# A change to a kernel

A Trainium2 kernel in raw Bass. Each change is traced through the code before it is run; then its result is given, and at the end why.

## The inputs

From the reference program:

~~~python
D_MODEL = 1024
BATCH = 1
SEQ = 1024
DEPTH = 1
DEC_BATCH = 8
DEC_SEQ = 1
PAST_LEN = 8192
PAGE_SIZE = 128
D_MIX = 2 * D_MODEL
D_SSD = D_MIX // 2
SSD_HEAD_DIM = 64
SSD_HEADS = D_SSD // SSD_HEAD_DIM
SSD_STATE = 128
SSD_GROUPS = 2
CONV_K = 4
SSD_CONV_DIM = D_SSD + 2 * SSD_GROUPS * SSD_STATE
D_MLSTM = D_MIX - D_SSD
MLSTM_HEADS = 4
MLSTM_DK = D_MLSTM // MLSTM_HEADS
MLSTM_DV = D_MLSTM // MLSTM_HEADS
CHUNK = 128
PEER_HEADS = 8
PEER_NKEYS = 128
PEER_EXPERTS = PEER_NKEYS * PEER_NKEYS
PEER_DKEY = 256
PEER_TOPK = 16
PEER_BLOCK = 256
ALPHA = (2.0 * DEPTH) ** 0.25
BETA = (8.0 * DEPTH) ** -0.25
LN_EPS = 1e-5
IN_SPLITS = (D_SSD, SSD_CONV_DIM, SSD_HEADS, D_MLSTM, D_MLSTM, D_MLSTM, MLSTM_HEADS, MLSTM_HEADS)
IN_COLS = sum(IN_SPLITS)
kernel_name = 'hybrid_ssd_mlstm_peer_step'
~~~

The reference program's inputs, by name, type and shape:

~~~text
x_prompt: float32 [1, 1024, 1024]
x_sample: float32 [8, 1, 1024]
state_ssd: float32 [1, 8, 16, 64, 128]
state_ssd_conv: float32 [1, 8, 3, 1536]
state_mlstm_c: float32 [1, 8, 4, 256, 256]
state_mlstm_n: float32 [1, 8, 4, 256]
state_mlstm_m: float32 [1, 8, 4]
state_mlstm_conv: float32 [1, 8, 3, 1024]
w_in: float32 [1, 1024, 5656]
conv_ssd_w: float32 [1, 4, 1536]
conv_ssd_b: float32 [1, 1536]
dt_bias: float32 [1, 16]
a_log: float32 [1, 16]
d_skip: float32 [1, 16]
ssd_norm_g: float32 [1, 1024]
conv_m_w: float32 [1, 4, 1024]
conv_m_b: float32 [1, 1024]
w_mq: float32 [1, 4, 256, 256]
w_mk: float32 [1, 4, 256, 256]
b_igate: float32 [1, 4]
b_fgate: float32 [1, 4]
mlstm_norm_g: float32 [1, 4, 256]
w_out: float32 [1, 2048, 1024]
ln1_g: float32 [1, 1024]
ln1_b: float32 [1, 1024]
peer_wq: float32 [1, 1024, 2048]
peer_keys: float32 [1, 8, 2, 128, 128]
peer_u: float32 [1, 16384, 1024]
peer_v: float32 [1, 16384, 1024]
ln2_g: float32 [1, 1024]
ln2_b: float32 [1, 1024]
~~~

## The kernel

This version passes the check below. Parts that the changes do not touch are left out, as marked.

~~~python
import concourse.bass as bass
from concourse import mybir
from concourse.alu_op_type import AluOpType as ALU
from contextlib import ExitStack
import numpy as np
P = 128
D = 1024
KD = D // P
SEQ = 1024
CH = 128
NCH = SEQ // CH
NSMP = 8
# ... lines 13 to 19 left out
PH, NK, TOPK = 8, 128, 16
# ... lines 21 to 32 left out
class Chain:
# ... lines 34 to 39 left out
    def link_plain(self, ins):
        self.link(ins)
        self.eng.sem_inc(self.plain, 1)
# ... lines 43 to 56 left out
def build(nc, a, o):
# ... lines 58 to 70 left out
    with top:
# ... lines 72 to 79 left out
        PB = top.enter_context(nc.psum_tensor("PB", [P, 8, 512], f32))
        ident = top.enter_context(nc.sbuf_tensor("ident", [P, P], f32))
# ... lines 82 to 84 left out
        with ExitStack() as ctx:
            def sb(name, shape, dt=f32):
                return ctx.enter_context(nc.sbuf_tensor(name, shape, dt))
            with ExitStack() as early:
                def sbe(name, shape):
                    return early.enter_context(nc.sbuf_tensor(name, shape, f32))
# ... lines 91 to 95 left out
            wtk0 = [sb(f"wtk{part}0", [P, KD, TW], f32r) for part in "hl"]
            wtr = sb("wtr", [P, KD, TW])
            cv = [sb(f"cv{i}", [P, NTOK]) for i in range(2)]
            with ExitStack() as tok:
                def sbt(name, shape, dt=f32):
                    return tok.enter_context(nc.sbuf_tensor(name, shape, dt))
                wtk1 = [sbt(f"wtk{part}1", [P, KD, TW], f32r) for part in "hl"]
# ... lines 103 to 105 left out
            wch = [[sb(f"wch{part}{i}", [P, KD, P], f32r) for part in "hl"] for i in range(2)]
# ... lines 107 to 165 left out
            with nc.Block() as block:
# ... lines 167 to 226 left out
                def _(pe):
# ... lines 228 to 230 left out
                    def row_terms(k, low):
                        for part in range(3):
                            for u, (x, w) in enumerate(terms((xh, xl), wrp)):
                                if (u == 2) == low:
                                    last = nc.tensor.matmul(PB[:, 5 + part, 0:TN], w[:, k, :], x[:, k, part * TN:(part + 1) * TN],
# ... lines 236 to 245 left out
                    for i in steps(pe, NCT // 2):
                        for q in range(2):
# ... lines 248 to 251 left out
                            for part in range(3):
                                for k in range(KD):
                                    for u, (x, w) in enumerate(terms((xh, xl), wch[q])):
                                        last = nc.tensor.matmul(PB[:, 3 * q + part, 0:TN], w[:, k, :], x[:, k, part * TN:(part + 1) * TN],
# ... lines 256 to 291 left out
                def _(act):
# ... lines 293 to 351 left out
                    for i, func in enumerate((ACT.Silu, ACT.Copy, ACT.Sigmoid)):
                        for u in range(18):
# ... lines 354 to 360 left out
                            else:
# ... lines 362 to 365 left out
                                act.sem_inc(s_te[b], 1)
# ... lines 367 to 381 left out
                def _(pool):
                    nc.gpsimd.memset(ident[:, :], 0.0).then_inc(s_id0, 1)
                    pool.wait_ge(s_id0, 1)
                    nc.gpsimd.affine_select(out=ident[:, :], in_=ident[:, :], compare_op=ALU.not_equal, fill=1.0,
                                            base=0, pattern=[[-1, P]], channel_multiplier=1).then_inc(s_id, 1)
                    pool.wait_ge(s_id, 1)
                    def split(parts, src, half, done, n):
                        pool.sem_inc(s_go, 1)
# ... lines 390 to 477 left out
        s_wo = [nc.alloc_semaphore(name=f"w_out{n}") for n in range(4)]
        with ExitStack() as late:
            wo = late.enter_context(nc.sbuf_tensor("wo", [P, 16, D], f32))
            mt0 = late.enter_context(nc.sbuf_tensor("mt0", [P, 12, CH], f32))
        with ExitStack() as ctx:
            build_scan(nc, a, o, ctx, sem, PB, ident, two, wo, s_wo, s_pre, pre, mt0, cht_d, chs_d, tok_d, rows_d, rows_s_d, bc_d, mixt_d)
# ... lines 484 to 488 left out
def build_scan(nc, a, o, ctx, sem, PB, ident, two, wo, s_wo, s_pre, pre, mt0, cht_d, chs_d, tok_d, rows_d, rows_s_d, bc_d, mixt_d):
# ... lines 490 to 492 left out
    V, S, G, T = nc.vector, nc.scalar, nc.gpsimd, nc.tensor
    B = NSMP
    def sb(name, shape, dt=f32):
        return ctx.enter_context(nc.sbuf_tensor(name, shape, dt))
# ... lines 497 to 543 left out
    s = {n: sem("scan_" + n) for n in (
# ... lines 545 to 547 left out
        "outs stored passed pad mt0").split()}
    ss = {n: sem("smp_" + n) for n in (
        "ld zo bct bcc bcd qk qkc exp arg nst cur decay outer st_new red c_new summed num numc num_out num_in den end").split()}
# ... lines 551 to 556 left out
        V.tensor_tensor_reduce(out=sq[0:r, :], in0=y, in1=y, scale=1.0 / D, scalar=EPS,
                               op0=ALU.mult, op1=ALU.add, accum_out=rs[0:r, 0:1])
# ... lines 559 to 591 left out
    def mix_transposes(pe, r, n):
        pe.wait_ge(s["dve_mix"], n + 1)
        for j in range(16):
            last = T.transpose(PB[:, 4 + j // 4, (j % 4) * CH:(j % 4) * CH + r], mix[0:r, j * P:(j + 1) * P], ident[0:r, 0:r])
# ... lines 596 to 618 left out
    with nc.Block() as block:
        @block.sync
        def _(sp):
            for i, q in pairs():
# ... lines 623 to 627 left out
                if i == 0:
                    sp.wait_ge(s_pre, 64)
                    sp.sem_inc(s["rb"], 16)
                    sp.sem_inc(s["ch"], 16)
                    sp.sem_inc(s["wqk"], 32)
# ... lines 633 to 665 left out
                sp.sem_inc(s["passed"], 1)
# ... lines 667 to 695 left out
        def _(pe):
            def sample_start():
                pe.wait_ge(ss["ld"], 16 * 9)
                for g in range(4):
                    last = T.transpose(PB[0:B, 6, g * P:(g + 1) * P], chs[:, BT0 + g, :], ident[:, :])
# ... lines 701 to 717 left out
            for i, q in pairs():
                free(pe, s["dve_c1"], i)
                pe.wait_ge(s["rows"], 16 * (i + 1))
                pe.sem_inc(s["passed"], 1)
                T.transpose(PB[:, 2, 256:256 + NROW], rows[:, :], ident[0:NROW, 0:NROW])
                pe.wait_ge(s["ch"], 16 * (i + 1))
                for g in range(NG):
                    T.transpose(PB[:, 2, g * NST:(g + 1) * NST], cht[:, BT0 + g, :], ident[:, :])
                for g in range(NG):
                    T.matmul(PB[:, 3, g * CH:(g + 1) * CH], cht[:, BT0 + g, :], cht[:, CT0 + g, :], start=True, stop=True)
                for j in range(8):
                    last = T.transpose(two(0)[:, j * P:(j + 1) * P], cht[:, j, :], ident[:, :])
# ... lines 730 to 743 left out
                pe.sem_inc(s["passed"], 1)
                for j in range(MH * KT):
                    last = T.transpose(two(0)[:, j * P:(j + 1) * P], kT[:, j, :], ident[:, :])
# ... lines 747 to 801 left out
            for j in range(8):
                T.matmul(two(4)[0:B, j * P:(j + 1) * P], ysc[:, j, :], ident[:, :], start=True, stop=False)
                last = T.matmul(two(4)[0:B, j * P:(j + 1) * P], ych[:, j, :], ident[:, :], start=False, stop=True)
# ... lines 805 to 823 left out
        def _(act):
            S.preload_act_table_set("natural_log_exp_and_others")
            def sample_start():
# ... lines 827 to 835 left out
                S.activation(wss[:, :, :], wss[:, :, :], ACT.Exp).then_inc(ss["exp"], 1)
# ... lines 837 to 959 left out
        def _(dve):
# ... lines 961 to 965 left out
            cp = Chain(dve, c_p, 0, s["passed"])
            def sample_start():
# ... lines 968 to 971 left out
                dve.wait_ge(ss["exp"], 1)
# ... lines 973 to 987 left out
            for i, q in pairs():
                ch = Chain(dve, c_d, DVE_LINKS * i, s["passed"])
# ... lines 990 to 1051 left out
def build_peer(nc, a, o, L_):
# ... lines 1053 to 1055 left out
    PB, ident, two, sem, wo, s_wo = (L_[k] for k in ("PB", "ident", "two", "sem", "wo", "s_wo"))
    mixt_d, wp_d = (L_[k] for k in ("mixt_d", "wp_d"))
    V, S, T = nc.vector, nc.scalar, nc.tensor
    GATHERED, DENSE, SAMPLE = 5, (5, 6, 7), 8
    ORDER = (0, 1, 5, 6, 2, 7, 3, 4, 8)
    PICK = {t: p for p, t in enumerate(ORDER)}
    NP = len(ORDER)
    ND = len(DENSE)
    TD = ND * CH
    HK = PH * TOPK
    U_SLOTS = GATHERED * CH
    LAG, LAG_PE, SD = TOPK, TOPK + 4, 320
    PE_ROWS = SD - LAG_PE
    SLOTS = U_SLOTS + LAG
    NBLK = NE // P
    GQ = TD // 4
    NG32 = TD // 32
    def dram(name, shape, dt=f32):
        return nc.dram_tensor(name, shape, dt).ap()
    x1_d = dram("x1all_d", (NPAD, D))
    xt_d = dram("xt_d", (ND, P, KD, CH))
    pk_d = dram("pk_d", (NCH + 1, P, 4, HK))
    gd_d = dram("gd_d", (NG32, P, NBLK * 32))
    def background(s):
        return (0, s) if s < 24 else ((s + 12) // 36, (s + 12) % 36)
    def v_rows(t):
        if t < LAG_PE:
            return ()
        if t < SD:
            return (t - LAG_PE,)
        if t < SD + LAG_PE - LAG:
            v = PE_ROWS + 2 * (t - SD)
            return (v, v + 1)
        return (t - LAG,)
    def by_dve(v):
        return max(0, v - PE_ROWS)
    def parts_before(p):
        return 2 * p + 2 if p else 0
    def quad_slot(q):
        return 246 + q * 72 // GQ
    def on_dve(q):
# ... lines 1097 to 1102 stand in the diff
    with ExitStack() as ctx:
        def sb(name, shape, dt=f32):
            return ctx.enter_context(nc.sbuf_tensor(name, shape, dt))
        with ExitStack() as first:
            first.enter_context(nc.sbuf_tensor("wo_hold", [P, 16, D], f32))
            wp = first.enter_context(nc.sbuf_tensor("wp", [P, NHC, KD, NK], f32))
        with ExitStack() as second:
            def sb2(name, shape):
                return second.enter_context(nc.sbuf_tensor(name, shape, f32))
            sb2("x1g_hold", [P, D])
            pkd = sb2("pkd", [P, ND, 3, HK])
            sb2("u_hold", [P, 3 * D - ND * 3 * HK])
            stag = sb2("stag", [P, 2, NBLK, 32])
            it = sb2("it", [P, ND, 3, HK])
            oha, ohb = sb2("oha", [P, 2, 4, P]), sb2("ohb", [P, 2, 4, P])
            itn = sb2("itn", [P, ND, HK])
            away = sb2("away", [P, 3, P])
            sb2("gap", [P, P])
            sb2("v_hold", [P, 3 * D + 6 * D])
            xraw = sb2("xraw", [P, KD, TD])
        x1g_b = sb("x1gb", [P, D])[:, :]
        x1d = sb("x1d", [P, ND, D])
        gbd = sb("gbd", [P, 2, NG32, 256])
        uts = sb("uts", [P, 2, 2, KD, P], f32r)
        ubd = [x1d[:, d, :] for d in range(ND)] + [sb("ubd3", [P, D])[:, :]]
        vbd = [sb(f"vbd{n}", [P, D])[:, :] for n in (3, 0, 1, 2)]
        vbd = vbd[1:] + vbd[:1]
        xds = sb("xds", [P, 2, KD, TD], f32r)
        vbd += [sb(f"vbd{n}", [P, D])[:, :] for n in (4, 5, 6, 7)]
        wd, hg = sb("wd", [P, 2, TD]), sb("hg", [P, 2, TD])
        wgs = sb("wgs", [P, NSMP, NSMP])
        sb("spare", [P, 4 * TD - NSMP * NSMP])
        work = sb("work", [P, 2 * D])
        mt = sb("mt", [P, 2, 4, CH])
        x1 = sb("x1", [P, D])
# ... lines 1138 to 1150 left out
        res = sb("res", [P, 4, PH, TOPK])
        topv = res[:, 0, :, :]
        res_ix = res[:, 3, :, :].rearrange("p h k -> p (h k)").bitcast(u32)
        exf = sb("exf", [P, PH, TOPK])
# ... lines 1155 to 1164 left out
        ixs = sb("ixs", [P, NSMP], u32)
        ggs, hids = sb("ggs", [P, NSMP]), sb("hids", [P, NSMP])
# ... lines 1167 to 1171 left out
        def gates_of(p):
            return res[:, 2, :, :] if p else gix[0][:, 0, :, :]
        def pair_major(row):
            return row.rearrange("p (a h m) -> p h m a", a=2, h=PH)
        s = {n: sem("pk_" + n) for n in (
            "xr gl1 gl2 mixg stt var sq mulg x1 x1c x1st x1t x1tc xtst sco scc hf top0 exp0 pick pkst "
            "iota iou passed ix0 dot gelu gate diag pv ax acc0 ysum yvar ysq ymul y stored "
            "kept dist ohx pkl pkt pkc oh gmm gev xdl xdh xdlo ut utc utl g1 hgs ws g2 x1dl tr trc sgel gz go").split()}
# ... lines 1180 to 1196 left out
        with nc.Block() as block:
            @block.sync
            def _(sp):
# ... lines 1200 to 1219 left out
                def load_first_gixv(part):
                    sp.wait_ge(s["ix0"], part + 1)
                    free(sp, s_gixv[0], 64 * part)
                    for e in range(2):
                        for g in range(2):
                            sp.dma_start(gixv[0][64 * e:64 * e + 64, 64 * g + 16 * part:64 * g + 16 * part + 16],
                                         gixu[0][64 * g:64 * g + 64, 64 * e + 16 * part:64 * e + 16 * part + 16]).then_inc(s_gixv[0], 16)
# ... lines 1227 to 1249 left out
                def load_v(b):
                    if b < 3:
                        sp.wait_ge(s["sco"], 4 * NP)
# ... lines 1253 to 1282 left out
                for t in range(SD):
                    q, at = background(t)
                    p = q + 1
                    if at == 0 and q + 2 < NP:
                        load_mt(q + 2, 1)
                    if at == 6 and q + 2 < NP:
                        load_mt(q + 2, 2)
                    if at == 10 and q + 2 < NP:
                        load_mt(q + 2, 3)
                    if at == 15 and p + 1 < NP:
                        load_x(p + 1)
                    if (t == 22 or at == 32) and q + 3 < NP:
# ... lines 1295 to 1305 left out
                    if t == 242:
                        sp.wait_ge(s["mixg"], 4 * NP - 3)
# ... lines 1308 to 1311 left out
                    if t == 254:
                        sp.wait_ge(s["x1"], NP)
                        wide(gb1[:, :], "ln2_g", s["gl1"])
                        wide(gb2[:, :], "ln2_b", s["gl2"])
                    if t == 274:
                        sp.wait_ge(s["sco"], 4 * NP)
# ... lines 1318 to 1338 left out
                for b in range(NBLK):
# ... lines 1340 to 1345 left out
                    if block_slot(b) <= 386 < block_slot(b + 1):
# ... lines 1347 to 1349 left out
                    if block_slot(b) <= 408 < block_slot(b + 1):
                        sp.wait_ge(s["ax"], by_dve(3 * CH))
                        load_gix(4)
                    if block_slot(b) <= 420 < block_slot(b + 1):
                        sp.wait_ge(s["pick"], NP - 1)
                        sp.wait_ge(s["mixg"], 4 * NP - 3)
# ... lines 1356 to 1358 left out
                    if block_slot(b) <= 560 < block_slot(b + 1):
# ... lines 1360 to 1371 left out
            def _(pool):
# ... lines 1373 to 1382 left out
                def gather_v(v):
# ... lines 1384 to 1390 left out
                    pool.sem_inc(s["passed"], 1)
                    at = 64 * e + 8 * h + m
                    gather(vbf[:, v % NB, :], "peer_v", (gixv if v < PE_ROWS else gixu)[n][:, at:at + 1], s_v[v % NB])
                for t in range(SLOTS):
# ... lines 1395 to 1399 left out
                    if t == U_SLOTS:
                        pool.wait_ge(s["trc"], 1)
                    if t < U_SLOTS + NSMP:
                        free(pool, s["dot"], t - 3)
                    pool.sem_inc(s["passed"], 1)
                    if t < U_SLOTS:
                        at = 64 * (k % 2) + 8 * h + k // 2
                        gather(ub[:, t % NB, :], "peer_u", gixu[c % 2][:, at:at + 1], s_u[t % NB])
                    elif t < U_SLOTS + NSMP:
                        gather(ub[:, t % NB, :], "peer_u", ixs[:, t - U_SLOTS:t - U_SLOTS + 1], s_u[t % NB])
# ... lines 1410 to 1417 left out
                for b in range(NSMP):
# ... lines 1419 to 1422 left out
                    pool.sem_inc(s["passed"], 1)
                    gather((vbf if b < NB else ub)[:, b % NB, :], "peer_v", ixs[:, b:b + 1], s_vs[b])
            @block.vector
            def _(dve):
                ch = Chain(dve, c_p, 0, s["passed"])
# ... lines 1428 to 1453 left out
                def past(n):
                    dve.wait_ge(c_p, n)
                    dve.sem_inc(s["passed"], 1)
# ... lines 1457 to 1474 left out
                def pick(p, part, step):
                    nh = 4 if p else 2
                    h0 = nh * part
                    hs, ls = slice(h0, h0 + nh), slice(2 * h0, 2 * (h0 + nh))
                    here = work[:, h0 * 2 * NK:(h0 + nh) * 2 * NK]
                    count = parts_before(p) + part + 1
                    steps1 = exf[:, hs, :]
# ... lines 1482 to 1484 left out
                    if step < nh:
                        if step % 2 == 0:
                            dve.wait_ge(s["scc"], 4 * p + (h0 + step) // 2 + 1)
# ... lines 1488 to 1501 left out
                    if (part, step) == (0, 0) and p >= 2:
# ... lines 1503 to 1516 left out
                    elif step < 3:
# ... lines 1518 to 1524 left out
                        ch.link(V.tensor_reduce(res[:, n, hs, :].rearrange("p h k -> p (h k)"), eqh, X, ALU.add))
                    else:
                        V.scalar_tensor_tensor(exf[:, hs, :], res[:, 0, hs, :], float(NK), res[:, 1, hs, :], ALU.mult, ALU.add).then_inc(s["hf"], 1)
                        dve.wait_ge(s["hf"], count)
                        if p == 0:
                            V.tensor_copy(pair_major(gixu[0])[:, hs, :, :], exf[:, hs, :].rearrange("p h (m a) -> p h m a", a=2)).then_inc(s["ix0"], 1)
                        else:
                            V.tensor_copy(pair_major(res_ix)[:, hs, :, :], exf[:, hs, :].rearrange("p h (m a) -> p h m a", a=2))
# ... lines 1533 to 1536 left out
                        if p and part:
                            last.then_inc(s["pick"], 1)
# ... lines 1539 to 1569 left out
                    free(dve, s["gmm"], q - 1)
                    for x in range(on_dve(q)):
                        V.scalar_tensor_tensor(oha[:, q % 2, x, :], iof[:, :], it[:, d, 0, t0 + x:t0 + x + 1],
                                               it[:, d, 2, t0 + x:t0 + x + 1].to_broadcast([P, P]), ALU.is_equal, ALU.mult)
                    V.tensor_tensor(ohb[:, q % 2, :, :], iof[:, :].unsqueeze(1).to_broadcast([P, 4, P]),
                                    it[:, d, 1, t0:t0 + 4].unsqueeze(2).to_broadcast([P, 4, P]), ALU.is_equal).then_inc(s["oh"], 1)
                def gated(b):
                    j = b // 8
                    if b % 8 == 0:
                        dve.wait_ge(s_gb[j % 2], 16 * (j // 2 + 1))
                    dve.wait_ge(s["hgs"], b + 1)
                    free(dve, s["g2"], b - 1)
                    V.tensor_tensor(wd[:, b % 2, :].rearrange("p (g t) -> p g t", t=32), hg[:, b % 2, :].rearrange("p (g t) -> p g t", t=32),
                                    gbd[:, j % 2, :, (b % 8) * 32:(b % 8 + 1) * 32], ALU.mult).then_inc(s["ws"], 1)
                def u_low(b, x):
                    dve.wait_ge(s["utc"], 2 * b + x + 1)
                    V.tensor_tensor(uts[:, b % 2, 1, 4 * x:4 * x + 4, :].rearrange("p k e -> p (k e)"), PB[:, 7, :],
                                    uts[:, b % 2, 0, 4 * x:4 * x + 4, :].rearrange("p k e -> p (k e)").bitcast(f32), ALU.subtract).then_inc(s["utl"], 1)
                dve.wait_ge(s["iou"], 1)
                V.tensor_copy(iof[:, :], iou).then_inc(s["iota"], 1)
                dve.wait_ge(s["iota"], 1)
                V.memset(ones4[:, :], TOPK - 1)
                V.tensor_tensor(fold[:, :], ident[:, 0:64], ident[:, 64:128], ALU.add)
                for n, first_of in enumerate((0, 16, 32, 40, 48, 52, 56, 60, 64, 66, 68, 70, 72, 74, 76, 78)):
                    last = V.memset(starts[:, n:n + 1], float(first_of))
                ch.link(last)
                for step in range(6):
                    norm1(0, step)
                dve.wait_ge(s["x1"], 1)
                V.tensor_copy(x1g_a[:, :], x1[:, :]).then_inc(s["x1c"], 1)
                dve.wait_ge(s["x1c"], 1)
                for step in range(8):
                    pick(0, 0, step)
                for t in range(SLOTS):
                    c, h, k = t // CH, t % CH // TOPK, t % TOPK
                    q, at = background(t)
                    if t == SD:
                        u_low(0, 0)
                    for b in range(NBLK - 1):
                        if block_slot(b) == t:
                            u_low(b + 1, 1)
                    if t < U_SLOTS + NSMP:
                        dve.wait_ge(s_u[t % NB], 16 * (t // NB + 1))
                        if t < U_SLOTS:
                            if t % CH == 0 and c:
                                dve.wait_ge(s_xg[(c - 1) % 2], 16 * ((c + 1) // 2))
                            by, into = x1g[c], hid[:, h % 2, k:k + 1]
                        else:
                            b = t - U_SLOTS
                            dve.wait_ge(s_xs[b % len(x1s)], 16 * (b // len(x1s) + 1))
                            by, into = x1s[b % len(x1s)], hids[:, b:b + 1]
                        V.tensor_tensor_reduce(out=ub[:, t % NB, :], in0=ub[:, t % NB, :], in1=by, scale=1.0, scalar=0.0,
                                               op0=ALU.mult, op1=ALU.add, accum_out=into).then_inc(s["dot"], 1)
                    if t % TOPK == 0 and t >= TOPK:
                        hv = t // TOPK - 1
                        dve.wait_ge(s["gelu"], hv + 1)
                        if 2 <= hv <= (PE_ROWS - 1) // TOPK + 2:
                            dve.wait_ge(s_wgv[hv % 2], 32 * (hv // 2))
                            dve.wait_ge(s["kept"], hv - 1)
                        if hv % PH == 0 and hv:
                            dve.wait_ge(s_gix[hv // PH % 2], 16 * ((hv // PH + 1) // 2))
                        V.tensor_tensor(wg[:, hv % 2, :].rearrange("p (a m) -> p m a", a=2), hid[:, hv % 2, :].rearrange("p (m a) -> p m a", a=2),
                                        gix[hv // PH % 2][:, 0, hv % PH, :].rearrange("p (m a) -> p m a", a=2), ALU.mult).then_inc(s["gate"], 1)
                        dve.wait_ge(s["gate"], hv + 1)
                    if t in SUMS:
                        add_sums(SUMS.index(t))
                    if t == SD:
                        add_sums(2)
                    if t in ACC0:
                        n = ACC0[t]
                        if n == 3:
                            dve.wait_ge(s["sco"], 4 * NP)
                            dve.wait_ge(s["xtst"], 16 * ND)
                        if n in (2, 4):
                            dve.wait_ge(s["stored"], 16 * {2: 2, 4: 3}[n])
                        dve.wait_ge(s_xg[(n - 1) % 2], 16 * ((n + 1) // 2))
                        V.tensor_scalar(acc[n], x1g[n], ALPHA, None, ALU.mult).then_inc(s["acc0"], 1)
                        dve.wait_ge(s["acc0"], n - 1)
                    for b in range(NBLK):
                        if block_slot(b) + 1 == t:
                            gated(b)
                    for v in v_rows(t):
                        if v >= PE_ROWS:
                            hv, col = v // TOPK, TOPK // 2 * (v % 2) + v % TOPK // 2
                            dve.wait_ge(s_v[v % NB], 16 * (v // NB + 1))
                            free(dve, s["ax"], by_dve(v))
                            y = acc[v // CH]
                            V.scalar_tensor_tensor(y, vbf[:, v % NB, :], wg[:, hv % 2, col:col + 1], y, ALU.mult, ALU.add).then_inc(s["ax"], 1)
                    for r in range(len(NORM2)):
                        if 1 <= t - NORM2[r] <= 12:
                            norm2(r, t - NORM2[r])
# ... lines 1661 to 1680 stand in the diff
                        u_low(0, 1)
                        u_low(1, 0)
                    for b in range(NBLK):
                        if block_slot(b) + 1 == t:
                            if b + 2 < NBLK:
                                u_low(b + 2, 0)
                    if t == 650:
                        dve.wait_ge(s["sgel"], 1)
                        for b in range(NSMP):
                            last = V.tensor_tensor(wgs[:, b, b:b + 1], hids[:, b:b + 1], ggs[:, b:b + 1], ALU.mult)
                        last.then_inc(s["gz"], 1)
                assert block_slot(NBLK - 1) + 1 < SLOTS
                for step in range(1, 13):
                    norm2(GATHERED - 1, step)
                dve.wait_ge(s["x1dl"], 16 * ND)
                for d in range(ND):
                    dve.wait_ge(s["g2"], NBLK + d)
                    ch.link(V.scalar_tensor_tensor(x1d[:, d, :], x1d[:, d, :], ALPHA, two(2 * d), ALU.mult, ALU.add))
                    V.bn_stats(st7[:, 0, :], x1d[:, d, 0:512])
                    ch.link_plain(V.bn_stats(st7[:, 1, :], x1d[:, d, 512:D]))
                    ch.link(V.bn_aggr(mvd[:, d, :], st7[:, :, :]))
                    V.tensor_scalar(mvd[:, d, 1:2], mvd[:, d, 1:2], EPS, None, ALU.add).then_inc(s["yvar"], 1)
                for d in range(ND):
                    dve.wait_ge(s["ysq"], GATHERED + d + 1)
                    ch.link(V.reciprocal(mvd[:, d, 1:2], mvd[:, d, 1:2]))
                    ch.link(V.scalar_tensor_tensor(x1d[:, d, :], x1d[:, d, :], mvd[:, d, 0:1], gb1[:, :], ALU.subtract, ALU.mult))
                    V.scalar_tensor_tensor(x1d[:, d, :], x1d[:, d, :], mvd[:, d, 1:2], gb2[:, :], ALU.mult, ALU.add).then_inc(s["y"], 1)
                r = NSMP
                dve.wait_ge(s["go"], 1)
                ch.link(V.scalar_tensor_tensor(x1[0:r, :], x1[0:r, :], ALPHA, two(6)[0:r, :], ALU.mult, ALU.add))
                for n in range(2):
                    last = V.bn_stats(st6[0:r, n, :], x1[0:r, n * 512:(n + 1) * 512])
                ch.link(last)
                ch.link(V.bn_aggr(mv[0:r, :], st6[0:r, :, :]))
                V.tensor_scalar(mv[0:r, 1:2], mv[0:r, 1:2], EPS, None, ALU.add).then_inc(s["yvar"], 1)
# ... lines 1716 to 1720 left out
            def _(act):
                def evac_scores(p, n):
# ... lines 1723 to 1725 left out
                    S.copy(work[:, n * 512:(n + 1) * 512], PB[:, 4 + n, :]).then_inc(s["scc"], 1)
# ... lines 1727 to 1738 left out
                def exp(p, part):
                    nh = 4 if p else 2
                    hs = slice(nh * part, nh * part + nh)
                    act.wait_ge(s["top0"], parts_before(p) + part + 1)
                    S.activation(gates_of(p)[:, hs, :], gates_of(p)[:, hs, :], ACT.Exp).then_inc(s["exp0"], 1)
# ... lines 1744 to 1771 left out
                        act.dma_start(gd_d[g], stag[:, g % 2, :, :].rearrange("p b t -> p (b t)")).then_inc(s_gst[g % 2], 16)
                def evac_ut(b, x):
                    act.wait_ge(s["ut"], 2 * b + x + 1)
                    free(act, s["g1"], b - 1)
                    if (b, x) == (0, 0):
                        act.wait_ge(s["gmm"], GQ)
                        for n in range(2):
                            act.wait_ge(s_gst[n], 16 * (NG32 // 2))
                    S.copy(uts[:, b % 2, 0, 4 * x:4 * x + 4, :].rearrange("p k e -> p (k e)"), PB[:, 7, :]).then_inc(s["utc"], 1)
                def dense_gelu(b):
                    act.wait_ge(s["g1"], b + 1)
                    free(act, s["ws"], b - 1)
                    S.activation(hg[:, b % 2, :], PB[:, 6, 0:TD], ACT.Gelu).then_inc(s["hgs"], 1)
                root1(0)
                evac_x1(0)
                evac_scores(0, 0)
                evac_scores(0, 1)
                exp(0, 0)
                for t in range(SLOTS):
                    q, at = background(t)
                    if q and at == 0 and q < NP:
                        evac_scores(q, 2)
                        evac_scores(q, 3)
                    for v in v_rows(t):
                        if v < PE_ROWS and v % 2 == 0:
                            n, hv, m = v // 2, v // TOPK, v % TOPK // 2
                            if m == 0:
                                act.wait_ge(s["gate"], hv + 1)
                                free(act, s["diag"], 8 * (hv - 1))
                                for e in range(2):
                                    last = S.copy(wgv[64 * e:64 * e + 64, hv % 2, 8 * e:8 * e + 8], wg[64 * e:64 * e + 64, hv % 2, 8 * e:8 * e + 8])
                                last.then_inc(s["kept"], 1)
                                act.wait_ge(s["kept"], hv + 1)
                                act.wait_ge(s_wgv[hv % 2], 32 * (hv // 2 + 1))
                            free(act, s["pv"], n - 1)
# ... lines 1807 to 1813 stand in the diff
                        if at == (4 if q else 11):
                            root1(q + 1)
                        if at == (12 if q else 16):
                            act.wait_ge(s["x1"], q + 2)
                            act.dma_start(x1_d[tok(ORDER[q + 1]), :], x1[:, :]).then_inc(s["x1st"], 16)
                        if at == (14 if q else 17):
                            evac_x1(q + 1)
                        if at == 16 and ORDER[q + 1] in DENSE:
                            act.wait_ge(s["x1tc"], q + 2)
                            act.dma_start(xt_d[DENSE.index(ORDER[q + 1])], x1T[:, :, :]).then_inc(s["xtst"], 16)
                        if t == 23 or at == 31:
                            evac_scores(q + 1, 0)
                            evac_scores(q + 1, 1)
                    if t in (5, 12, 20):
# ... lines 1828 to 1835 stand in the diff
                        if t - NORM2[r] == 13:
                            store_y(r)
                    if t in (244, 245, 246):
                        d = t - 244
                        act.wait_ge(s["pkt"], d + 1)
                        S.copy(it[:, d, :, :].rearrange("p a n -> p (a n)"), PB[:, 2 + d % 2, 0:3 * HK])
                        S.activation(itn[:, d, :], PB[:, 2 + d % 2, 2 * HK:3 * HK], ACT.Copy, scale=-1.0).then_inc(s["pkc"], 1)
                    for n in range(GQ):
                        if quad_slot(n) == t:
                            one_hots(n)
                    for n in range(GQ):
                        if quad_slot(n) + 1 == t:
                            evac_gates(n)
                    if t == 284:
                        act.wait_ge(s["xdl"], 16 * ND)
                        S.copy(xds[:, 0, :, :], xraw[:, :, :]).then_inc(s["xdh"], 1)
                    if t == SD:
                        evac_ut(0, 0)
                        evac_ut(0, 1)
                        evac_ut(1, 0)
                    for b in range(NBLK):
                        if block_slot(b) == t:
                            if b + 1 < NBLK:
                                evac_ut(b + 1, 1)
                            dense_gelu(b)
                            if b + 2 < NBLK:
                                evac_ut(b + 2, 0)
                    if t == 649:
                        act.wait_ge(s["dot"], U_SLOTS + NSMP)
                        S.activation(hids[:, :], hids[:, :], ACT.Gelu).then_inc(s["sgel"], 1)
                    if t % TOPK == TOPK - 1 and t < U_SLOTS:
                        act.wait_ge(s["dot"], t + 1)
                        S.activation(hid[:, t // TOPK % 2, :], hid[:, t // TOPK % 2, :], ACT.Gelu).then_inc(s["gelu"], 1)
                root2(GATHERED - 1, mv7[:, 1:2])
                for d in range(ND):
# ... lines 1871 to 1873 left out
                    store_y(GATHERED + d)
                root2(NCH, mv[0:NSMP, 1:2])
                act.wait_ge(s["y"], NCH + 1)
                act.dma_start(o["y"][SEQ:NTOK, :], x1[0:NSMP, :]).then_inc(s["stored"], 16)
                act.wait_ge(s["stored"], 16 * (NCH + 1))
            @block.tensor
            def _(pe):
                def mix(p, j):
                    m = 4 * p + j // 4 - 3
                    if j % 4 == 0:
                        pe.wait_ge(s_mt[m % 2], 16 * (m // 2 + 1))
                    if j == 0:
                        free(pe, s["stt"], p)
                    for h in range(2):
                        last = T.matmul(PB[:, 2 + h, :], mt[:, m % 2, j % 4, :], wo[:, j, h * 512:(h + 1) * 512], start=j == 0, stop=j == 15)
                    if j % 4 == 3:
                        last.then_inc(s["mixg"], 1)
                def transposes(p):
                    pe.wait_ge(s["x1"], p + 1)
                    free(pe, s["scc"], 4 * p)
                    pe.sem_inc(s["passed"], 1)
                    for j in range(KD):
                        last = T.transpose(PB[:, 6 + j // 4, (j % 4) * CH:(j % 4 + 1) * CH], x1[:, j * P:(j + 1) * P], ident[:, :])
                    last.then_inc(s["x1t"], 1)
                def score(p, i):
                    n, kk = i // KD, i % KD
                    if p == 0 and kk == 0:
                        pe.wait_ge(s_wp[n], 16 * 4)
                    if i == 0:
                        pe.wait_ge(s["x1tc"], p + 1)
                    last = T.matmul(PB[:, 4 + n, :].rearrange("p (h n) -> p h n", h=4), x1T[:, kk, :], wp[:, 4 * n:4 * n + 4, kk, :],
                                    start=kk == 0, stop=kk == KD - 1)
                    if kk == KD - 1:
                        last.then_inc(s["sco"], 1)
                def block_transposes(b, x):
# ... lines 1909 to 1915 stand in the diff
                        last = T.transpose(PB[:, 7, j * P:(j + 1) * P], ubd[b % 4][:, (4 * x + j) * P:(4 * x + j + 1) * P], ident[:, :])
                    last.then_inc(s["ut"], 1)
                def block_u(b, x):
                    if b == 0 and x == 0:
                        pe.wait_ge(s["xdlo"], 4)
                    if x == 0:
                        free(pe, s["hgs"], b)
                    pe.wait_ge(s["utl"], 2 * b + x + 1)
                    for k in range(4 * x, 4 * x + 4):
                        for n, (ul, xl) in enumerate(((0, 0), (0, 1), (1, 0))):
                            last = T.matmul(PB[:, 6, 0:TD], uts[:, b % 2, ul, k, :], xds[:, xl, k, :],
                                            start=(k, n) == (0, 0), stop=(k, n) == (KD - 1, 2))
                    if x == 1:
                        last.then_inc(s["g1"], 1)
                def block_v(b):
                    if b == 0:
                        pe.wait_ge(s["ysum"], 3)
                        pe.wait_ge(s["gev"], GQ)
                    pe.wait_ge(s_vb[b % 8], 16 * (b // 8 + 1))
                    pe.wait_ge(s["ws"], b + 1)
                    for d in range(ND):
                        for n in range(2):
                            last = T.matmul(PB[:, 2 * d + n, :], wd[:, b % 2, d * CH:(d + 1) * CH], vbd[b % 8][:, n * 512:(n + 1) * 512],
                                            start=b == 0, stop=b == NBLK - 1)
                        if d == ND - 1 or b == NBLK - 1:
                            last.then_inc(s["g2"], 1)
                pe.wait_ge(s_wo[3], 16)
                for j in range(12, 16):
                    mix(0, j)
                transposes(0)
                for i in range(16):
                    score(0, i)
                for j in range(16):
                    mix(1, j)
                for i in range(16, 32):
                    score(0, i)
                for t in range(SD):
                    q, at = background(t)
# ... lines 1954 to 1972 left out
                        if 18 <= t < 23:
                            for i in range(32 * (t - 18) // 5, 32 * (t - 17) // 5):
                                score(1, i)
                    else:
                        if q + 2 < NP:
                            if 2 <= at <= 12:
                                mix(q + 2, at - 2)
                            elif at >= 31:
                                mix(q + 2, at - 20)
                        if q + 1 < NP:
                            if at == 13:
                                transposes(q + 1)
                            if 15 <= at <= 30:
                                score(q + 1, 2 * (at - 15))
                                score(q + 1, 2 * (at - 15) + 1)
                    if t in (243, 244, 245):
                        d = t - 243
                        if d == 0:
                            pe.wait_ge(s["stt"], NP)
                            pe.wait_ge(s["pkl"], 16 * ND)
                        else:
                            free(pe, s["pkc"], d - 1)
                        pe.sem_inc(s["passed"], 1)
                        for x in range(3):
                            last = T.transpose(PB[:, 2 + d % 2, x * HK:(x + 1) * HK], pkd[:, d, x, :], ident[:, :])
                        last.then_inc(s["pkt"], 1)
                    for m in range(GQ):
                        if quad_slot(m) + 1 == t:
                            pe.wait_ge(s["oh"], m + 1)
                            pe.wait_ge(s["ohx"], m + 1)
                            if m < 2:
                                pe.wait_ge(s["pkc"], ND)
                            else:
                                pe.wait_ge(s["gev"], m - 1)
# ... lines 2007 to 2018 stand in the diff
                for b in range(NBLK + 1):
                    if b + 1 < NBLK:
                        block_transposes(b + 1, 1)
                    if b < NBLK:
                        block_u(b, 0)
                        block_u(b, 1)
                    if b + 2 < NBLK:
# ... lines 2026 to 2031 stand in the diff
                        pe.wait_ge(s["utl"], 2 * NBLK)
                        for n in range(NSMP):
                            pe.wait_ge(s_vs[n], 16)
                            for x in range(2):
                                last = T.matmul(PB[0:NSMP, 6 + x, :], wgs[:, n, :], (vbf if n < NB else ub)[:, n % NB, x * 512:(x + 1) * 512],
                                                start=n == 0, stop=n == NSMP - 1)
                        last.then_inc(s["go"], 1)
def kernel(x_prompt, x_sample, state_ssd, state_ssd_conv, state_mlstm_c, state_mlstm_n, state_mlstm_m,
           state_mlstm_conv, w_in, conv_ssd_w, conv_ssd_b, dt_bias, a_log, d_skip, ssd_norm_g, conv_m_w, conv_m_b,
           w_mq, w_mk, b_igate, b_fgate, mlstm_norm_g, w_out, ln1_g, ln1_b, peer_wq, peer_keys, peer_u, peer_v,
           ln2_g, ln2_b):
    import concourse.bacc as bacc
    from concourse.bass_utils import run_bass_kernel_spmd
    x = np.concatenate([x_prompt[0], x_sample[:, 0]], axis=0)
    w = np.asarray(w_in[0])
    cols = np.cumsum((D, D + 2 * NG * NST, NH, D, D, D, MH, MH))
    z, xbc, dtw, um, vm, om, iw, fw = np.split(w, cols[:-1], axis=1)
    def k_major(m):
        return m.reshape(-1, P, m.shape[-1]).transpose(1, 0, 2)
    chan = np.concatenate([xbc, um], axis=1).reshape(KD, P, NCT, P).transpose(2, 1, 0, 3)
    tok = np.concatenate([z, vm, om], axis=1).reshape(KD, P, NTB, TW).transpose(2, 1, 0, 3)
    row = np.zeros((D, P), w.dtype)
    row[:, 0:NH], row[:, 32:32 + MH], row[:, 64:64 + MH] = dtw, iw, fw
    gate_b = np.zeros((16, 4), w.dtype)
    gate_b[0:NH, 0], gate_b[0:MH, 1], gate_b[0:MH, 2], gate_b[0:NH, 3] = dt_bias[0], b_igate[0], b_fgate[0], a_log[0]
    conv_w = np.concatenate([np.concatenate([conv_ssd_w[0], conv_m_w[0]], axis=1),
                             np.concatenate([conv_ssd_b[0], conv_m_b[0]])[None]], axis=0)
    conv_s = np.concatenate([state_ssd_conv[0], state_mlstm_conv[0]], axis=2)
    wq = np.asarray(peer_wq[0]).reshape(D, NHC, P)
    arrays = {
        "x_tok": np.concatenate([x, np.zeros((NPAD - NTOK, D), x.dtype)], axis=0),
        "x_t": k_major(np.asarray(x).T),
        "w_ch": chan, "w_tok": tok, "w_row": k_major(row), "gate_b": gate_b,
        "conv_w": conv_w.T.reshape(NCT, P, TAPS + 1),
# ... lines 2066 to 2108 left out
~~~

## The check

Each version is built for the chip and then run in the instruction-level simulator with its race detector on. The run must end, and the outputs must be finite and agree with the reference within bounds. A version can fail by a data race, a semaphore race, a deadlock, NaN or inf, wrong values, a read of memory that it has not written, or a refusal by the build. The simulator fills memory that was never written with NaN and refuses most reads of bytes that still belong to an earlier tile. The race detector takes semaphore waits and drains, with what follows from them, as order. Queue order serves between TensorE's matmuls and transposes, except in the row-tile case below; on another engine it does not order a compute instruction's write after an earlier compute instruction's read, whatever the distance. It also counts as data races, when nothing orders them, two engines on one PSUM bank and 32-partition quadrant, reads included; two matmuls from different row tiles of one tiling mode into one bank and quadrant; and two Pool instructions in which different Q7 cores both read or both write the same 16 partitions, the cores being counted from each operand's start partition. A wait on an engine's compute instruction covers its earlier compute instructions. Most reads of SBUF or PSUM bytes last written under another tensor's name are refused, padding included.

## Change 1, to the kernel above

~~~diff
--- before.py
+++ after.py
@@ -1097,6 +1097,11 @@
         return 2 - q % 2
     def block_slot(b):
         return SD + 1 + b * 13 // 5
+    LATE, LATE_STEP = 330, 3
+    def late_step(t):
+        n = t - LATE
+        return n // LATE_STEP if n >= 0 and n % LATE_STEP == 0 and n // LATE_STEP < 22 else None
+    TURN_BLOCK, TURN_SLOT = 36, 424
     SUMS = (CH + LAG_PE, 2 * CH + LAG_PE)
     NORM2 = (258, 278, 400, 528)
     ACC0 = {302: 2, 390: 3, 440: 4}
@@ -1661,20 +1666,23 @@
                     for step in range(24):
                         if 1 + step * 21 // 23 == t:
                             pick(0, 1 + step // 8, step % 8)
-                    if 1 <= q < NP:
+                    if 1 <= q < NP - 1:
                         for step in range(22):
                             if 1 + step * 34 // 21 == at:
                                 pick(q, step // 11, step % 11)
+                    if late_step(t) is not None:
+                        pick(NP - 1, late_step(t) // 11, late_step(t) % 11)
                     norm_at = (1, 2, 3, 6, 7, 11) if q else (8, 9, 10, 12, 13, 15)
                     if q + 1 < NP and at in norm_at:
                         norm1(q + 1, norm_at.index(at))
                     for n in range(GQ):
                         if quad_slot(n) == t:
                             one_hots(n)
+                    if t == TURN_SLOT:
+                        dve.wait_ge(s["tr"], 1)
+                        V.tensor_copy(ixs[:, :], PB[:, 6, TD:TD + NSMP])
+                        V.tensor_copy(ggs[:, :], PB[:, 6, TD + NSMP:TD + 2 * NSMP]).then_inc(s["trc"], 1)
                     if t == 316:
-                        dve.wait_ge(s["tr"], 1)
-                        V.tensor_copy(ixs[:, :], PB[:, 7, 0:NSMP])
-                        V.tensor_copy(ggs[:, :], PB[:, 7, NSMP:2 * NSMP]).then_inc(s["trc"], 1)
                         dve.wait_ge(s["sco"], 4 * NP)
                         V.memset(wgs[:, :, :], 0.0)
                     if t == SD:
@@ -1807,7 +1815,7 @@
                             for g in range(2):
                                 last = S.activation(dg[:, n % 2, g, :], fold[:, :], ACT.Copy, scale=wgv[:, hv % 2, 8 * g + m:8 * g + m + 1])
                             last.then_inc(s["diag"], 1)
-                    if q >= 2 and at == 0 and q <= NP:
+                    if q >= 2 and at == 0 and q < NP:
                         act.wait_ge(s["pick"], q - 1)
                         act.dma_start(pk_d[ORDER[q - 1]].rearrange("p a (h k) -> p a h k", h=PH), res[:, :, :, :]).then_inc(s["pkst"], 16)
                     if q + 1 < NP:
@@ -1828,8 +1836,11 @@
                         exp(0, (5, 12, 20).index(t) + 1)
                     if t in (6, 8):
                         evac_scores(0, t // 2 - 1)
-                    if 1 <= q < NP and at in (13, 31):
+                    if 1 <= q < NP - 1 and at in (13, 31):
                         exp(q, at // 31)
+                    for part in range(2):
+                        if t == LATE + LATE_STEP * (11 * part + 7) + 1:
+                            exp(NP - 1, part)
                     for r in range(len(NORM2)):
                         if t - NORM2[r] == 3:
                             root2(r, mv7[:, 1:2])
@@ -1909,7 +1920,7 @@
                     if x == 0:
                         pe.wait_ge(s_ub[b % 4], 16 * (b // 4 + 1))
                     if b == 0 and x == 0:
-                        pe.wait_ge(s["trc"], 1)
+                        pe.wait_ge(s["scc"], 4 * NP)
                     free(pe, s["utl"], 2 * b + x)
                     pe.sem_inc(s["passed"], 1)
                     for j in range(4):
@@ -2007,12 +2018,6 @@
                             for x in range(4):
                                 last = T.matmul(PB[:, 2 + m % 2, :].rearrange("p (b t) -> p b t", t=4)[:, :, x], ohb[:, m % 2, x, :], oha[:, m % 2, x, :], start=True, stop=True)
                             last.then_inc(s["gmm"], 1)
-                    if t == 314:
-                        pe.wait_ge(s["pick"], NP - 1)
-                        pe.wait_ge(s["scc"], 4 * NP)
-                        pe.sem_inc(s["passed"], 1)
-                        T.transpose(PB[:, 7, 0:NSMP], exf[0:NSMP, :, :].rearrange("p h k -> p (h k)"), ident[0:NSMP, 0:NSMP])
-                        T.transpose(PB[:, 7, NSMP:2 * NSMP], res[0:NSMP, 2, :, :].rearrange("p h k -> p (h k)"), ident[0:NSMP, 0:NSMP]).then_inc(s["tr"], 1)
                 block_transposes(0, 0)
                 block_transposes(0, 1)
                 block_transposes(1, 0)
@@ -2026,6 +2031,11 @@
                         block_transposes(b + 2, 0)
                     if b:
                         block_v(b - 1)
+                    if b == TURN_BLOCK:
+                        pe.wait_ge(s["pick"], NP - 1)
+                        pe.sem_inc(s["passed"], 1)
+                        T.transpose(PB[:, 6, TD:TD + NSMP], exf[0:NSMP, :, :].rearrange("p h k -> p (h k)"), ident[0:NSMP, 0:NSMP])
+                        T.transpose(PB[:, 6, TD + NSMP:TD + 2 * NSMP], res[0:NSMP, 2, :, :].rearrange("p h k -> p (h k)"), ident[0:NSMP, 0:NSMP]).then_inc(s["tr"], 1)
                     if b == NBLK:
                         pe.wait_ge(s["gz"], 1)
                         pe.wait_ge(s["hgs"], NBLK)
~~~

### Trace

1. Hunks in order.
   - Setup: adds `LATE` 330, `LATE_STEP` 3, `late_step`, `TURN_BLOCK` 36 and `TURN_SLOT` 424.
   - DVE: `pick(8, ...)` leaves background q = 8 for the late slots. It touches `work`, `exf`, `res`, `top0`, `exp0`, `hf`, `pick`. The copies to `ixs` and `ggs` move from slot 316, bank 7, to slot 424, bank 6 columns 384:400. `wgs` memset stays at 316.
   - ACT: the store of `pk_d[8]` at q = 9 goes (`pkst`). `exp(8, part)` moves to late slots.
   - PE: the wait of `block_transposes(0, 0)` changes from `trc` to `scc`. The two sample transposes leave t = 314, bank 7, and go to the end of b = 36, bank 6 (`tr`).

2. Late slots. Steps run at 330, 333, ..., 393 (n = 21). Part 0 step 7 is at 351, part 1 step 7 (step 18) at 384. `exp` stands at 330 + 21 + 1 = 352 and 330 + 54 + 1 = 385. Before, step 7 was at 12 and `exp` at 13, then 30 and 31, so the one-slot lag is kept. `exp(8, 0)` waits `top0` for 18 + 0 + 1 = 19, then 20, and p = 8 is still the last pick. Can ACT slot 352 and DVE slot 351 block each other? The DVE waits on ACT printed for the slots up to that one concern events of the same or an earlier slot: `gated(b)` needs `hgs` from slot t - 1, and `u_low(b + 1, 1)` needs `evac_ut` of slot t. Neither needs ACT 352. No cycle.

3. Does anything overwrite `work` before 393? `evac_scores(q, 2)` and `(q, 3)` stop at q = 8 (t = 276), and `evac_scores(q + 1, ...)` stops with q + 1 < 9. For the overlay: the third list starts with `x1gb` 4096 bytes, `x1d` 12288, `gbd` 24576, `uts` 16384, `ubd3` 4096, four `vbd` 16384, `xds` 24576, four more `vbd` 16384, and `wd` to `spare` 12288. That totals 131072, so `work` begins past `wo_hold` plus `wp` (131072) and past the `second` list. The ring loads printed do not land in it. Parts of `pick` and `norm2` are left out; their scratch cannot be judged.

4. `pkst`. Stores now run for q = 2..8, seven in all, total 112. The wait behind the test of `pick` for p >= 2 is left out; a release of the preceding pick's store for p = 8 would need seven. `load_gix(4)` concerns `PICK[4]` = 7, whose store is the q = 8 one, the seventh. The sample's row of `pk_d` has no printed reader, since its values go through the transposes. No printed wait asks for an eighth.

5. `block_transposes(0, 0)` writes bank 7. The old `trc` wait covered the DVE reads of bank 7 and, through `tr`, `scc`. Those DVE reads are gone from bank 7, and `scc` >= 36 covers the ACT evacuations of banks 4 to 7. This hunk closes for bank 7. The memset of `wgs` at byte 124928, over `wp`, still waits `sco` 36.

6. Operands of the moved transposes: output `PB[:, 6, 384:392]` and `392:400`, fp32, inside 512 columns, with inputs of 8 partitions by 128 columns and the matching identity. Legal. `exf` and `res` are ordered by `pe.wait_ge(s["pick"], NP - 1)`, met at DVE slot 393. The next block's `start=True` clears bits but not bytes 384:400, by the Trainium skill's PSUM page, so the sample values survive.

7. Who else uses bank 6 when the transposes run? PE at b = 36 issues `block_transposes(37, 1)`, `block_u(36, 0)`, `block_u(36, 1)` with `last.then_inc(s["g1"], 1)` making `g1` 37, then `block_transposes(38, 0)`, `block_v(35)`, and then the new lines. ACT's `dense_gelu(36)` does `act.wait_ge(s["g1"], b + 1)`, that is 37, and reads `PB[:, 6, 0:TD]` over all partitions. It is released by the matmul just before and ends with `hgs` = 37. Does PE wait for `hgs` 37 before the transposes?
   - `block_u(36, 0)` frees on `hgs` 36 only.
   - `block_transposes(38, 0)` frees on `utl` 76, the subtraction `u_low(37, 1)`. That needs `evac_ut(37, 1)`, which ACT issues in slot `block_slot(36)` = 321 + 93 = 414, before `dense_gelu(36)`.
   - `block_v(35)` waits `ws` 36, made by `gated(35)` at DVE slot 321 + 91 + 1 = 413, needing `hgs` 36.
   - `pick` 8 is from slot 393.
   - The loads behind `s_ub` for block 38 and `s_vb` for block 35 need earlier buffers released (blocks 34 and 27); their code is left out, but no buffer reuse there depends on gelu 36.

   None of the printed waits gives 37. The body of `free` is left out; its uses, such as `free(act, s["ws"], b - 1)` for a two-deep buffer, match a wait for n. Columns 384:400 are disjoint from 0:384, but the PSUM page makes bank × quadrant the unit of collision, and the check counts it too. The next PE wait on `hgs` 37 is in `block_u(37, 0)`, after the transposes.

8. The reader side, DVE slot 424: `dve.wait_ge(s["tr"], 1)` orders the copies after the transposes and PE's earlier compute instructions, not against PE's later writes. Block slots are 39 → 422 and 40 → 425. PE's `block_u(40, 0)` needs `hgs` 40 (ACT slot 422) and `utl` 81, then `block_u(40, 1)` needs `utl` 82, made by `u_low(40, 1)` at DVE slot 422. All are available before the DVE copies at 424, so PE may write bank 6 while DVE reads columns 384:400. No printed PE wait near there names `trc`; its only printed waiter left is Pool at `t == U_SLOTS`. `dense_gelu(40)` on ACT reads the same bank once `g1` is 41 with `ws` 39, again with no link to the copies. This is a second, separate conflict, on both sides.

9. Contrast inside the kernel: at b = NBLK the bank 6 and 7 matmuls are preceded by `pe.wait_ge(s["hgs"], NBLK)` and `pe.wait_ge(s["utl"], 2 * NBLK)`. The turn block carries only the `pick` wait.

10. Deadlock check: DVE 424 waits for PE b = 36, which needs `ws` 36 (slot 413), `utl` 76 (slot 414) and `pick` (393), all earlier. Pool's `trc` wait at 640 comes after 424. No cycle.

11. Weighing: counts, values and progress hold on the printed lines. The bank 6 use does not. The transposes at b = 36 are unordered with ACT's `dense_gelu(36)` read, and the slot 424 copies are unordered with `block_u(40)` and the gelu reads. The first conflict is met earliest. Both rest on absent semaphore edges, so they hold on every schedule for a detector of order. The forecast is a PSUM bank data race.

Verdict before the run: it fails with a data race (chance of passing: 4 in 100).

### Result

The version failed with a data race.

~~~text
PsumBankConflict: PSUM bank conflict (core 0): Activation READ(PB) and the earlier PE WRITE(PB) both use PSUM bank 6, partitions 0-31, and nothing orders them: the earlier instruction is PE instruction #7035 and engine Activation is only synchronized with PE instructions through #7023.
Prior Instruction I-28649 :  PE Matmult out=[dt.float32@PB_set+3464:[[4096, 128], [1, 8]]] in=[dt.float32@ident_set:[[128, 8], [1, 8]], dt.float32@res_set+256:[[512, 8], [1, 128]]] start_tensor_calc=True stop_tensor_calc=True is_transpose=True tile_size=(32, 128) tile_position=(0, 0)  update:S[pk_tr]++1
Current Instruction I-23539 : ACT Activation wait:S[pk_ws]>=35 out=[dt.float32@hg_set:[[768, 128], [1, 384]]] in=[dt.float32@PB_set+3072:[[4096, 128], [1, 384]], 0, 1, 0] func=ActivationFunctionType.Gelu  update:S[pk_hgs]++1
~~~

## Trying a fix

Step 7, with step 8's second conflict to mend too. ACT's `pk_ws` wait of 35 marks `dense_gelu(36)`; PE #7035, beyond synchronized #7023, carries `pk_tr`. PE needs `hgs` 37 before the transposes and `trc` after them; DVE must then copy before slot 417, hence 416.

~~~diff
--- before.py
+++ after.py
@@ -1102,5 +1102,5 @@
         n = t - LATE
         return n // LATE_STEP if n >= 0 and n % LATE_STEP == 0 and n // LATE_STEP < 22 else None
-    TURN_BLOCK, TURN_SLOT = 36, 424
+    TURN_BLOCK, TURN_SLOT = 36, 416
     SUMS = (CH + LAG_PE, 2 * CH + LAG_PE)
     NORM2 = (258, 278, 400, 528)
@@ -2033,8 +2033,10 @@
                         block_v(b - 1)
                     if b == TURN_BLOCK:
+                        pe.wait_ge(s["hgs"], TURN_BLOCK + 1)
                         pe.wait_ge(s["pick"], NP - 1)
                         pe.sem_inc(s["passed"], 1)
                         T.transpose(PB[:, 6, TD:TD + NSMP], exf[0:NSMP, :, :].rearrange("p h k -> p (h k)"), ident[0:NSMP, 0:NSMP])
                         T.transpose(PB[:, 6, TD + NSMP:TD + 2 * NSMP], res[0:NSMP, 2, :, :].rearrange("p h k -> p (h k)"), ident[0:NSMP, 0:NSMP]).then_inc(s["tr"], 1)
+                        pe.wait_ge(s["trc"], 1)
                     if b == NBLK:
                         pe.wait_ge(s["gz"], 1)
~~~

Bank 6 passes in order from `dense_gelu(36)` to the transposes, the DVE copies and `block_u(37, 0)`. The new risk is deadlock. PE needs `ws` 36 from slot 413, `utl` 76 and `hgs` 37 from slot 414; DVE first needs later PE work at slot 417, in `u_low(38, 1)`. Slot 416 lies between, so no cycle shows. Left-out lines around the late `pick` remain the main doubt. Chance of passing: 88 in 100.

The patched version passed the check.

The run confirms that the patched version builds, ends without deadlock and gives right outputs in the simulator; it was not run on a chip. No run tested the `hgs` wait or the `trc` wait with slot 416 alone. The patch cures the fault. It orders a little more than bank 6 needs: PE stands at `trc` before `block_transposes(38, 1)` too, which writes bank 7 and does not need that wait. The late picks stay.

## Why change 1 failed

The rule is bank × quadrant, from the check and the Trainium skill's PSUM page, so disjoint columns do not help. Before the change, the sample transposes wrote bank 7 after `scc` 36, and `block_transposes(0, 0)` waited for `trc`.

The missing order matters on a chip too: by that page, a TensorE write overlapping a ScalarE read there raises `PSUM_COLLISION` and the read mostly returns wrong data. The run does not show whether the two would overlap in time on a chip.

The trace in hindsight. Step 7 decided it, naming the exact pair and the missing `hgs` 37. Its block slots and counts hold when recounted.

The second conflict, in step 8, follows from the printed waits but was not run by itself. The patched version lacks it, since PE waits for `trc` before `block_u(37, 0)` and the copies come at slot 416.

Steps 3 and 4 rested partly on left-out parts of `pick`, `norm2` and `load_gix`. The pass keeps the late picks and the seven `pkst` stores, so it settles those doubts for the simulator. The body of `free` was also left out; the printed wait of the gelu confirms the reading taken.

To carry over. When a small PSUM result is moved into spare columns of a bank that a pipelined loop uses, check by bank and quadrant: the new write must be ordered, before or after, against every access there by another engine, such as the reader that the preceding matmul released, and the new read likewise against the loop's accesses from other engines. Here the new write waits for that reader, and the loop's next access waits for the new reader.
